# A change to a kernel

A Trainium2 kernel in Tile for eight cores. Each change is traced through the code before it is run; then its result is given, and at the end why.

## The inputs

From the reference program:

~~~python
D_MODEL = 1024
BATCH = 1
SEQ = 256
DEPTH = 1
N_META = 16
S5_GROUP = 16
S5_GROUPS = 32
S5_WIDTH = S5_GROUP * S5_GROUPS
S5_STATE = 64
DT_MIN = 0.001
DT_MAX = 0.1
HG_HEADS = 4
HG_HEAD_DIM = 128
HG_WIDTH = HG_HEADS * HG_HEAD_DIM
CHUNK = 64
N_BRANCH = 2
IN_WIDTH = S5_WIDTH + 4 * HG_WIDTH + N_BRANCH * D_MODEL
IN_SPLITS = (S5_WIDTH, S5_WIDTH + HG_WIDTH, S5_WIDTH + 2 * HG_WIDTH,
             S5_WIDTH + 3 * HG_WIDTH, S5_WIDTH + 4 * HG_WIDTH)
N_EXPERTS = 32
TOP_K = 4
D_EXPERT = D_MODEL
SWIGLU_ALPHA = 1.702
SWIGLU_LIMIT = 7.0
MOE_BLOCK = 256
EPS = 1e-6
kernel_name = "hybrid_s5_hgrn2_moe_meta"
~~~

The reference program's inputs, by name, type and shape, before any split over the cores:

~~~text
x: bfloat16 [1, 256, 1024]
meta_tokens: bfloat16 [16, 1024]
norm1_gain: bfloat16 [1, 1024]
w_in: bfloat16 [1, 1024, 4608]
s5_lambda_re: bfloat16 [1, 32, 64]
s5_lambda_im: bfloat16 [1, 32, 64]
s5_log_dt: bfloat16 [1, 32]
s5_b_re: bfloat16 [1, 32, 64, 16]
s5_b_im: bfloat16 [1, 32, 64, 16]
s5_c_re: bfloat16 [1, 32, 16, 64]
s5_c_im: bfloat16 [1, 32, 16, 64]
s5_d: bfloat16 [1, 32, 16]
s5_w_glu: bfloat16 [1, 512, 512]
hgrn_lb_logits: bfloat16 [2, 512]
hgrn_norm_gain: bfloat16 [1, 512]
w_branch_s5: bfloat16 [1, 512, 1024]
w_branch_hgrn: bfloat16 [1, 512, 1024]
w_out: bfloat16 [1, 1024, 1024]
norm2_gain: bfloat16 [1, 1024]
w_router: bfloat16 [1, 1024, 32]
b_router: bfloat16 [1, 32]
w_gate_up: bfloat16 [1, 32, 1024, 2048]
b_gate_up: bfloat16 [1, 32, 2048]
w_down: bfloat16 [1, 32, 1024, 1024]
b_down: bfloat16 [1, 32, 1024]
final_norm_gain: bfloat16 [1024]
~~~

## The kernel

This version passes the check below. Parts that the changes do not touch are left out, as marked.

~~~python
import contextlib
import math
import numpy as np
import concourse.bass as bass
from concourse import mybir
ALL = ("core_a", "core_b", "hbm")
F32 = mybir.dt.float32
BF16 = mybir.dt.bfloat16
I32 = mybir.dt.int32
U8 = mybir.dt.uint8
AF = mybir.ActivationFunctionType
OP = mybir.AluOpType
AX = mybir.AxisListType
CAP = 64
REST = 256 - CAP
RING1 = 11
RING2 = 4
T = 272
MAGIC = 12582912.0
TWO_PI = 6.2831845
SEGS = ((64, 0), (32, 512), (32, 768))
NSEG = len(SEGS)
GATHER = dict(repeat="R (q s) f -> S (R q) s f", sizes={"s": 8})
def input_shard_spec():
    return {
        "w_gate_up": (None, ALL, None, None),
        "w_down": (None, ALL, None, None),
        "b_gate_up": (None, ALL, None),
        "s5_lambda_re": (None, ALL, None),
        "s5_lambda_im": (None, ALL, None),
        "s5_log_dt": (None, ALL),
        "s5_b_re": (None, ALL, None, None),
        "s5_b_im": (None, ALL, None, None),
        "s5_c_re": (None, ALL, None, None),
        "s5_c_im": (None, ALL, None, None),
        "s5_d": (None, ALL, None),
        "s5_w_glu": (None, None, ALL),
        "w_branch_s5": (None, None, ALL),
        "w_branch_hgrn": (None, None, ALL),
        "w_out": (None, None, ALL),
        "hgrn_norm_gain": (None, ALL),
        "norm2_gain": (None, None),
        "w_router": (None, ALL, None),
    }
def _tables():
    p = np.arange(128)
    f = {}
    f["bmask"] = np.stack([(g == 2 * j + p // 64) for j in range(2) for g in range(4)], 1)
    f["cmaskC"] = np.stack([((p // 16) == 2 * j + g) for j in range(2) for g in range(2)], 1)
    f["cmask"] = np.stack([(p // 32 == c) for c in range(4)], 1)
    off, cols, o = {}, [], 0
    for k, v in f.items():
        off[k] = (o, o + v.shape[1])
        o += v.shape[1]
        cols.append(v.astype(np.float32))
    f32 = np.concatenate(cols, 1)
    return f32, off
def kernel(tc, ins, outs):
    nc = tc.nc
    out = outs[0]
    f32np, foff = _tables()
    t_f32 = nc.inline_tensor(f32np, name="tab_f32")
    V, S, G, PE, SP = nc.vector, nc.scalar, nc.gpsimd, nc.tensor, nc.sync
    def act(out, in_, func, **kw):
        return S.activation(out, in_, func, **kw)
    def tt(out, a, b, op, eng=None):
        return (eng or V).tensor_tensor(out=out, in0=a, in1=b, op=op)
    def ts(out, a, s1, s2, op0, op1=None, eng=None):
        if op1 is None:
            return (eng or V).tensor_scalar(out=out, in0=a, scalar1=s1, scalar2=None, op0=op0)
        return (eng or V).tensor_scalar(out=out, in0=a, scalar1=s1, scalar2=s2, op0=op0, op1=op1)
    def stt(out, a, s, b, op0, op1, **kw):
        return V.scalar_tensor_tensor(out=out, in0=a, scalar=s, in1=b, op0=op0, op1=op1, **kw)
    es = contextlib.ExitStack()
    with es:
        cp = es.enter_context(tc.sbuf_pool(name="const", bufs=1))
        wp = es.enter_context(tc.sbuf_pool(name="wts", bufs=RING1))
        pp = es.enter_context(tc.psum_pool(name="ps", bufs=8))
        def ct(shape, dt, name):
            return cp.tile(shape, dt, name=name)
        def ps(shape, name, dt=F32):
            return pp.tile(shape, dt, name=name, tag="ps")
        y1all = ct([64, 8, 256], BF16, "y1all")
        p2all = ct([128, 8, 256], BF16, "p2all")
        mall = ct([128, 8, 256], BF16, "mall")
        h1all = ct([128, 8, 256], BF16, "h1all")
        lgall = ct([128, 8, 66], F32, "lgall")
        rsall = [ct([128, 8, 2 * w], BF16, f"rsall{q}") for q, (w, _) in enumerate(SEGS)]
        h2all = [ct([128, 8 + 2 * (q == NSEG - 1), w + 2], F32, f"h2all{q}") for q, (w, _) in enumerate(SEGS)]
        exch = [y1all, p2all, mall, h1all, *rsall, *h2all, lgall]
        es.enter_context(tc.manual_schedule())
        cc = es.enter_context(
            tc.collective(
                replica_groups=[list(range(8))], shared_outs=[t[:] for t in exch], sems=5 + 2 * NSEG
            )
        )
        S.preload_act_table_set("exp_and_others")
        tcol = ct([128, T], F32, "tcol")
        G.iota(tcol[:], pattern=[[1, T]], base=0, channel_multiplier=0, allow_small_or_imprecise_dtypes=True)
        pcol = ct([128, 1], F32, "pcol")
        G.iota(pcol[:], pattern=[[0, 1]], base=0, channel_multiplier=1, allow_small_or_imprecise_dtypes=True)
        xr = ct([128, 2, 1024], BF16, "xr")
        xin = ins["x"][0].rearrange("(t p) c -> t p c", p=128)
        SP.dma_start(out=xr[:, 0], in_=xin[0])
        cf = ct([128, f32np.shape[1]], F32, "cf")
        SP.dma_start(out=xr[:, 1], in_=xin[1])
        wo = ct([128, 8, 128], BF16, "wo")
        SP.dma_start(out=wo[:], in_=ins["w_out"][0].rearrange("(p s) c -> p s c", s=8))
        gq = ct([20, 128], BF16, "gq")
        S.dma_start(out=gq[16:18], in_=ins["s5_lambda_re"][0].rearrange("(j g) p -> j (g p)", j=2))
        S.dma_start(out=gq[18:20], in_=ins["s5_lambda_im"][0].rearrange("(j g) p -> j (g p)", j=2))
        xm = ct([16, 1024], BF16, "xm")
        S.dma_start(out=xm[:], in_=ins["meta_tokens"][:, :])
        S.dma_start(out=gq[0:8], in_=ins["norm1_gain"][0].rearrange("(k p) -> k p", p=128))
        S.dma_start(out=gq[8:16], in_=ins["norm2_gain"][0].rearrange("(k p) -> k p", p=128))
        ldq = ct([2, 2], BF16, "ldq")
        G.dma_start(out=ldq[:], in_=ins["s5_log_dt"][0].rearrange("(j g) -> j g", j=2))
        wglu = ct([64, 8, 64], BF16, "wglu")
        G.dma_start(out=wglu[:], in_=ins["s5_w_glu"][0].rearrange("(p s) c -> p s c", s=8))
        G.dma_start(out=cf[:], in_=t_f32[:, :])
        pid = SP.partition_id()
        pidv = V.partition_id()
        hd = (pid // 2) * 128
        own = pid * 64
        oth = hd + 64 - (pid % 2) * 64
        def C(name):
            a, b = foff[name]
            return cf[:, a:b]
        esA = contextlib.ExitStack()
        sp = esA.enter_context(tc.sbuf_pool(name="work", bufs=1))
        def wt(shape, dt, name, tag=None):
            return sp.tile(shape, dt, name=name, tag=tag or name)
        wi = wt([128, 8, 768], BF16, "wi", tag="wi")
        win = ins["w_in"][0].rearrange("(k p) c -> p k c", p=128)
        segs = [
            (0, own, 64),
            (64, 2048 + own, 64),
            (256, 1024 + hd, 128),
            (128, 512 + hd, 128),
            (640, 1536 + oth, 64),
            (704, 1536 + own, 64),
            (384, 2560 + pid * 128, 128),
            (512, 3584 + pid * 128, 128),
        ]
        br = ct([128, 2, 16], BF16, "br")
        bi = ct([128, 2, 16], BF16, "bi")
        cr_ = ct([64, 64], BF16, "cr_")
        ci_ = ct([64, 64], BF16, "ci_")
        lbq = ct([2, 128], BF16, "lbq")
        for i, (c0, src, n) in enumerate(segs):
            SP.dma_start(out=wi[:, :, c0 : c0 + n], in_=win[:, :, bass.ds(src, n)])
            if i == 2:
                SP.dma_start(out=br[:], in_=ins["s5_b_re"][0].rearrange("(j g) p h -> (g p) j h", j=2))
                SP.dma_start(out=bi[:], in_=ins["s5_b_im"][0].rearrange("(j g) p h -> (g p) j h", j=2))
            if i == 4:
                SP.dma_start(out=cr_[:], in_=ins["s5_c_re"][0].rearrange("g h p -> (g h) p"))
                SP.dma_start(out=ci_[:], in_=ins["s5_c_im"][0].rearrange("g h p -> (g h) p"))
            if i == 2:
                SP.dma_start(out=lbq[:], in_=ins["hgrn_lb_logits"][:, bass.ds(hd, 128)])
        hown = ct([128, 2, 128], BF16, "hown")
        wb = ct([128, 8, 128], BF16, "wb")
        SP.dma_start(out=wb[0:64], in_=ins["w_branch_s5"][0].rearrange("(p s) c -> p s c", s=8))
        SP.dma_start(out=wb[64:128], in_=ins["w_branch_hgrn"][0].rearrange("(p s) c -> p s c", s=8))
        wr = ct([128, 32], BF16, "wr")
        g2o = ct([128, 1], BF16, "g2o")
        row = ct([1, 160], BF16, "row")
        gfbr = ct([128, 160], BF16, "gfbr")
        gfo, brt = gfbr[:, 0:128], gfbr[:, 128:160]
        bgu = ct([8, 4, 256], BF16, "bgu")
        bdn = ct([32, 128], BF16, "bdn")
        pidg = G.partition_id()
        def late_loads():
            G.dma_start(out=wr[:], in_=ins["w_router"][0])
            G.dma_start(out=row[:, 128:160], in_=ins["b_router"][0].rearrange("(o c) -> o c", o=1))
            G.dma_start(out=bgu[:], in_=ins["b_gate_up"][0].rearrange("e (j r) -> j e r", j=8))
            o = 0
            for w, c in SEGS:
                sl = bass.ds(pidg * w + c, w)
                G.dma_start(out=bdn[:, o : o + w], in_=ins["b_down"][0][:, sl])
                G.dma_start(out=row[:, o : o + w], in_=ins["final_norm_gain"][sl].rearrange("(o c) -> o c", o=1))
                o += w
        stream, slots = [], []
        def paced(dst, src):
            d = SP.dma_start(out=dst, in_=src)
            if len(stream) >= 4:
                tc.add_manual_dep(
                    d.ins,
                    stream[-4].ins.name,
                    mybir.DependencyInfo(mybir.DependencyClass.Sync, mybir.DependencyReason.DATA),
                    reason="pace",
                )
            stream.append(d)
        def load_slot(i, pool, tag):
            e, q = divmod(i, 6)
            w = pool.tile([128, 4096], BF16, name="w", tag=tag)
            if q < 4:
                v = w[:].rearrange("p (k c) -> p k c", k=2)
                for k in range(2):
                    r = 256 * q + 128 * k
                    for h in range(2):
                        c = slice(1024 * h, 1024 * h + 1024)
                        paced(v[:, k, c], ins["w_gate_up"][0, e, r : r + 128, c])
            elif e < 3:
                v = w[:].rearrange("p (j c) -> p j c", j=4)
                for j in range(4):
                    r = 512 * (q - 4) + 128 * j
                    paced(v[:, j, :], ins["w_down"][0, e, r : r + 128, :])
            else:
                v = w[:].rearrange("p (j c) -> p j c", j=8)
                src = ins["w_down"][0, e].rearrange("(j p) c -> p j c", p=128)
                if q == 4:
                    pieces = [(a, a + 2, 0, 512) for a in range(0, 8, 2)]
                else:
                    pieces = [(0, 4, 0, 256), (4, 8, 0, 256), (0, 4, 256, 512), (4, 6, 256, 512), (6, 8, 256, 512)]
                for a, b, c, d in pieces:
                    paced(v[:, a:b, c:d], src[:, a:b, 512 * (q - 4) + c : 512 * (q - 4) + d])
            slots.append(v)
        for i in range(RING1):
            load_slot(i, wp, "w")
        identb = ct([128, 128], BF16, "identb")
        ones = ct([128, 128], BF16, "ones")
        eps = ct([128, 1], F32, "eps")
        rmask = ct([128, T], F32, "rmask")
        warm = ct([128, 512], BF16, "warm")
        V.memset(ones[:], 1.0)
        V.memset(warm[:], 0.0)
        V.memset(eps[:], 1e-6)
        quarter = ct([128, 1], F32, "quarter")
        V.memset(quarter[:], 0.25)
        V.memset(rmask[:], 1.0)
        V.memset(rmask[:, 0:1], 0.0)
        V.memset(rmask[:, 16:272].rearrange("p (c l) -> p c l", l=32)[:, :, 0:1], 0.0)
        ssq = ct([128, 3], F32, "ssq")
        V.memset(ssq[:], 1.0)
        mhalf = ct([128, 3], F32, "mhalf")
        mone = ct([128, 3], F32, "mone")
        V.memset(mhalf[:], -0.5)
        V.memset(mone[:], -1.0)
        pm = ct([2, 1], BF16, "pm")
        ts(pm[:], pcol[0:2], -2.0, 1.0, OP.mult, OP.add)
        ts(identb[:], tcol[:, 0:128], pcol[:], None, OP.is_equal)
        def warm_at(tile_, n):
            w = tile_[:].rearrange("p a b -> p (a b)")
            for _ in range(n):
                PE.matmul(w, ones[:], warm[:], start=True, stop=True)
        def warm_pe(n):
            w_ps = ps([128, 512], "w_ps")
            for _ in range(n):
                PE.matmul(w_ps[:], ones[:], warm[:], start=True, stop=True)
        warm_pe(5)
        ldb = ct([2, 2, 64], BF16, "ldb")
        V.tensor_copy(out=ldb[:], in_=ldq[:].unsqueeze(2).to_broadcast([2, 2, 64]))
        gt_ps = ps([128, 22], "gt_ps", BF16)
        PE.transpose(gt_ps[:, 0:20], gq[:], identb[0:20, 0:20])
        PE.transpose(gt_ps[:, 20:22], ldb[:].rearrange("p g c -> p (g c)"), identb[0:2, 0:2])
        g12 = ct([128, 22], F32, "g12")
        warm_pe(7)
        lr, li, ldt = g12[:, 16:18], g12[:, 18:20], g12[:, 20:22]
        junk = wt([128, 1024], BF16, "junk", tag="x2b")
        junk2 = wt([128, 1024], BF16, "junk2", tag="x2a")
        s_ = {}
        def sm(name, n=2):
            s_[name] = wt([128, n], F32, "s5_" + name)
            return s_[name][:]
        dt, x_, th, e_, tx = sm("dt"), sm("x"), sm("th"), sm("e"), sm("tx")
        tu, nn, tri, trs = sm("tu"), sm("nn"), sm("tri", 6), sm("trs", 6)
        tur = tri[:, 0:2]
        sinw, cosw, shw = trs[:, 0:2], trs[:, 2:4], trs[:, 4:6]
        r1 = ct([128, 3], F32, "r1")
        act(junk[:], xr[:, 0], AF.Square, accum_out=ssq[:, 0:1])
        S.copy(out=g12[:], in_=gt_ps[:])
        act(dt, ldt, AF.Exp)
        act(junk[0:16], xm[:], AF.Square, accum_out=ssq[0:16, 2:3])
        stt(junk2[:], xr[:, 1], 1.0, xr[:, 1], OP.mult, OP.mult, accum_out=ssq[:, 1:2])
        m_, m2, rec, lrr, lii = sm("m"), sm("m2"), sm("rec"), sm("lrr"), sm("lii")
        lam_ops = [
# ... lines 277 to 312 left out
            act(ph[:, j, :], tcol[:], AF.Copy, scale=tur[:, j : j + 1])
            act(ph[:, 2 + j, :], tcol[:], AF.Identity, scale=tur[:, j : j + 1], bias=quarter[:])
        em1 = sm("em1")
        ts(em1, e_, 1.0, None, OP.add, eng=G)
        tt(em1, em1, tx, OP.mult, eng=G)
        rr = sm("rr")
        ts(rr, em1, 1.0, None, OP.add, eng=G)
        nr = sm("nr")
        tt(nr, em1, cosw, OP.mult, eng=G)
        sh2 = sm("sh2")
        tt(sh2, shw, shw, OP.mult, eng=G)
        ts(sh2, sh2, -2.0, None, OP.mult, eng=G)
        tt(nr, sh2, nr, OP.add, eng=G)
        ni = sm("ni")
        tt(ni, rr, sinw, OP.mult, eng=G)
        a1, a2, cre, cim = sm("a1"), sm("a2"), sm("cre"), sm("cim")
        a3, a4 = sm("a3"), sm("a4")
        tt(a1, nr, lrr, OP.mult, eng=G)
        tt(a2, ni, lii, OP.mult, eng=G)
        tt(a3, ni, lrr, OP.mult, eng=G)
        tt(a4, nr, lii, OP.mult, eng=G)
        tt(cre, a1, a2, OP.add, eng=G)
        tt(cim, a3, a4, OP.subtract, eng=G)
        bbr = wt([128, 2, 16], F32, "bbr")
        bbi = wt([128, 2, 16], F32, "bbi")
        tmpb = wt([128, 2, 16], F32, "tmpb")
        tmpc = wt([128, 2, 16], F32, "tmpc")
        def b16(a):
            return a.unsqueeze(2).to_broadcast([128, 2, 16])
        tt(tmpb[:], bi[:], b16(cim), OP.mult, eng=G)
        tt(bbr[:], br[:], b16(cre), OP.mult, eng=G)
        tt(bbr[:], bbr[:], tmpb[:], OP.subtract, eng=G)
        tt(tmpc[:], br[:], b16(cim), OP.mult, eng=G)
        tt(bbi[:], bi[:], b16(cre), OP.mult, eng=G)
        tt(bbi[:], bbi[:], tmpc[:], OP.add, eng=G)
        bd = wt([128, 2, 2, 64], BF16, "bd")
        bm = C("bmask").rearrange("p (j g) -> p j g", j=2)
        for j in range(2):
            for c, src in enumerate((bbr, bbi)):
                tt(
                    bd[:, j, c, :].rearrange("p (g h) -> p g h", g=4),
                    src[:, j, :].unsqueeze(1).to_broadcast([128, 4, 16]),
                    bm[:, j, :].unsqueeze(2).to_broadcast([128, 4, 16]),
                    OP.mult,
                    eng=G,
                )
        dsk = ct([64, 1], BF16, "dsk")
        G.dma_start(out=dsk[:], in_=ins["s5_d"][0].rearrange("g (h o) -> (g h) o", o=1))
        hgain = ct([128, 1], BF16, "hgain")
        G.dma_start(out=hgain[64:128, :], in_=ins["hgrn_norm_gain"][0].rearrange("(c o) -> c o", o=1))
        cx = wt([64, 2, 4, 64], BF16, "cx")
        for c, src in enumerate((cr_, ci_)):
            tt(
                cx[:, c],
                src[:].unsqueeze(1).to_broadcast([64, 4, 64]),
                C("cmaskC")[0:64].unsqueeze(2).to_broadcast([64, 4, 64]),
                OP.mult,
                eng=G,
            )
        asb = wt([128, 2, 128], BF16, "asb")
        G.memset(asb[:], 0.0)
        xg = wt([128, 8, T], BF16, "xg")
        tps = [ps([128, 2, T], "tp", BF16) for _ in range(4)]
        for i, (n, lo) in enumerate(((128, 16), (128, 144), (16, 0))):
            for k in range(8):
                src = xn[:, i, 128 * k : 128 * k + 128] if n == 128 else xnm[:, 128 * k : 128 * k + 128]
                PE.transpose(tps[k // 2][:, k % 2, lo : lo + n], src, identb[0:n, 0:n])
        for k in range(4):
            act(xg[:, k], tps[k // 2][:, k % 2], AF.Copy, scale=g12[:, k : k + 1])
        for k in (4, 6):
            tt(
                xg[:, k : k + 2], tps[k // 2][:],
                g12[:, k : k + 2].unsqueeze(2).to_broadcast([128, 2, T]), OP.mult,
            )
        ts(pn[:], ph[:], MAGIC, MAGIC, OP.add, OP.subtract)
        tt(ph[:], ph[:], pn[:], OP.subtract)
        def proj(c0, m, lo, name, p=None, ks=range(8)):
            p = p if p is not None else ps([m, T - lo], name)[:]
            for k in ks:
                PE.matmul(p, wi[:, k, c0 : c0 + m], xg[:, k, lo:T], start=(k == 0), stop=(k == 7))
            return p
        uo = proj(0, 128, 0, "uo")
        uT = wt([64, T], BF16, "uT")
        S.copy(out=uT[:], in_=uo[0:64, :])
        tab = wt([128, 4, T], F32, "tab")
        act(tab[:], ph[:], AF.Sin, scale=TWO_PI)
        S.preload_act_table_set("exp_and_others")
        tabb = wt([128, 4, 256], BF16, "tabb")
        lbt = ct([128, 5], F32, "lbt")
        bt_ps = ps([64, 4, 128], "bt_ps", BF16)
        for j in range(2):
            for c in range(2):
                PE.transpose(bt_ps[:, 2 * j + c, :], bd[:, j, c, :], identb[:])
        bt = wt([64, 4, 128], BF16, "bt")
        V.tensor_copy(out=bt[:], in_=bt_ps[:])
        f_ps = proj(256, 128, 0, "f_ps", ks=range(2))
        bu = []
        for i in range(4):
            b = ps([128, T], "bu")
            PE.matmul(b[:], bt[:, i, :], uT[:], start=True, stop=True)
            bu.append(b)
        lb_ps = ps([128, 1], "lb_ps")
        PE.matmul(lb_ps[:], lbq[:], pm[:], start=True, stop=True)
        act(lbt[:, 1:2], lb_ps[:], AF.Tanh, scale=0.5)
        proj(256, 128, 0, "f_ps", f_ps, range(2, 8))
        W = [wt([128, 4, T], F32, "W0", tag="bigA"), wt([128, 4, T], F32, "W1", tag="bigB")]
        for j in range(2):
            cj, sj = tab[:, 2 + j, :], tab[:, j, :]
            tt(W[j][:, 0], bu[2 * j][:], cj, OP.mult)
            tt(W[j][:, 1], bu[2 * j + 1][:], sj, OP.mult)
            tt(W[j][:, 0], W[j][:, 0], W[j][:, 1], OP.add, eng=G)
            tt(W[j][:, 2], bu[2 * j + 1][:], cj, OP.mult)
            tt(W[j][:, 3], bu[2 * j][:], sj, OP.mult)
            tt(W[j][:, 2], W[j][:, 2], W[j][:, 3], OP.subtract, eng=G)
        G.tensor_copy(out=tabb[:], in_=tab[:, :, 16:])
        thf = wt([128, T], F32, "thf")
        act(thf[:], f_ps, AF.Tanh, scale=0.5)
        tho = wt([128, 256], F32, "tho")
        act(tho[64:128], uo[64:128, 16:], AF.Tanh, scale=0.5)
        sgo = wt([128, 256], F32, "sgo")
        q_ps = proj(128, 128, 16, "q_ps")
        qT = wt([128, 256], F32, "qT")
        thq = wt([128, 256], F32, "thq")
        act(thq[:], q_ps, AF.Tanh, scale=0.5)
        ts(lbt[:, 2:3], lbt[:, 1:2], -0.25, 0.25, OP.mult, OP.add)
        ts(lbt[:, 3:4], lbt[:, 2:3], -1.0, 1.0, OP.mult, OP.add)
        ts(lbt[:, 4:5], lbt[:, 2:3], -1.0, None, OP.mult)
        fT = wt([128, T], F32, "fT")[:]
        kT = wt([128, T], F32, "kT")[:]
        ts(fT, thf[:], lbt[:, 2:3], lbt[:, 3:4], OP.mult, OP.add)
        ts(kT, thf[:], lbt[:, 4:5], lbt[:, 2:3], OP.mult, OP.add, eng=G)
        stt(sgo[64:128], tho[64:128], 1.0, uo[64:128, 16:], OP.add, OP.mult)
        stt(qT[:], thq[:], 1.0, q_ps, OP.add, OP.mult)
        zz = [wt([128, 2, T], BF16, "zz0"), wt([128, 2, T], BF16, "zz1")]
        for j in range(2):
            rb = rr[:, j : j + 1].to_broadcast([128, T])
            for c in range(2):
                V.tensor_tensor_scan(
                    out=zz[j][:, c], data0=rb, data1=W[j][:, 2 * c], initial=0.0, op0=OP.mult, op1=OP.add
                )
        v_ps = ps([128, 3, 128], "v_ps")
        for i, (n, lo) in enumerate(((128, 16), (128, 144), (16, 0))):
            for k in range(8):
                PE.matmul(
                    v_ps[0:n, i, :], xg[:, k, lo : lo + n], wi[:, k, 640:768],
                    start=(k == 0), stop=(k == 7),
                )
        vn = wt([128, 3, 128], BF16, "vn")
        S.copy(out=vn[:, 0:2], in_=v_ps[:, 0:2])
        S.copy(out=vn[0:16, 2], in_=v_ps[0:16, 2])
        g_ps = ps([128, 2, 256], "g_ps")
        for i in range(2):
            proj(384 + 128 * i, 128, 16, "g", g_ps[:, i, :])
        ct_ps = ps([128, 4, 64], "ct_ps", BF16)
        for c in range(2):
            for j in range(2):
                PE.transpose(
                    ct_ps[:, 2 * c + j, :],
                    cx[:, c, 2 * j : 2 * j + 2, :].rearrange("p a b -> p (a b)"),
                    identb[0:64, 0:64],
                )
        ctr = wt([128, 2, 64], BF16, "ctr")
        nct = wt([128, 4, 64], BF16, "nct")
        S.copy(out=ctr[:], in_=ct_ps[:, 0:2, :])
        S.mul(nct[:], ct_ps[:], -1.0)
        gth = wt([128, 2, 256], F32, "gth")
        act(gth[:], g_ps[:], AF.Tanh, scale=0.5)
        hgt = wt([128, 9, T], F32, "hgt", tag="wi")
        lf, bT, e1, e2, exq, exk, exb, ro = (hgt[:, i, :] for i in range(8))
        S.preload_act_table_set("natural_log_exp_and_others")
        act(lf, fT, AF.Ln)
        late_loads()
        pr = [wt([128, 4, 256], BF16, "pr0"), wt([128, 4, 256], BF16, "pr1")]
        y_ps = ps([64, 256], "y_ps")
        n = 0
        for j in range(2):
            cj, sj = tabb[:, 2 + j, :], tabb[:, j, :]
            zr, zi = zz[j][:, 0, 16:], zz[j][:, 1, 16:]
            tt(pr[j][:, 0], zr, cj, OP.mult)
            tt(pr[j][:, 1], zi, sj, OP.mult)
            tt(pr[j][:, 2], zr, sj, OP.mult)
            tt(pr[j][:, 3], zi, cj, OP.mult)
            for q, w in enumerate((ctr[:, j], nct[:, j], nct[:, 2 + j], nct[:, 2 + j])):
                PE.matmul(y_ps[:], w, pr[j][:, q, :], start=(n == 0), stop=(n == 7))
                n += 1
        xo_ps = ps([128, 2, 128], "xo_ps", BF16)
        G.tensor_copy(out=hown[:], in_=xr[:, :, bass.ds(pidg * 128, 128)])
        for t in range(2):
            PE.transpose(xo_ps[:, t, :], hown[:, t, :], identb[:])
        xoT = ct([128, 256], BF16, "xoT")
        S.copy(out=xoT[:].rearrange("p (t c) -> p t c", t=2), in_=xo_ps[:])
        wrf = ct([128, 32], F32, "wrf")
        V.tensor_copy(out=g2o[:], in_=g12[:, bass.ds(pidv + 8, 1)])
        tt(wrf[:], wr[:], g2o[:].to_broadcast([128, 32]), OP.mult)
        usb = ct([128, 128], BF16, "usb")
        ts(usb[:], tcol[:, 0:128], pcol[:], None, OP.is_gt)
        am = ct([128, 4, 32], U8, "am")
        stt(
            am[:], tcol[:, 0:128].rearrange("p (c l) -> p c l", c=4), pcol[:],
            C("cmask").unsqueeze(2).to_broadcast([128, 4, 32]), OP.is_ge, OP.mult,
        )
        bone = ct([8, 8, CAP], BF16, "bone")
        V.tensor_copy(out=bone[:], in_=identb[0:8, 0:8].unsqueeze(2).to_broadcast([8, 8, CAP]))
        warm_pe(16)
        vb = wt([128, 2, 4, 128], BF16, "vb", tag="x4")
        for t in range(2):
            tt(
                vb[:, t],
                vn[:, t, :].unsqueeze(1).to_broadcast([128, 4, 128]),
                C("cmask").unsqueeze(2).to_broadcast([128, 4, 128]),
                OP.mult,
                eng=G,
            )
        V.tensor_tensor_scan(out=bT, data0=rmask[:], data1=lf, initial=0.0, op0=OP.mult, op1=OP.add)
        b3 = bT[:, 16:].rearrange("p (c l) -> p c l", l=32)
        e13 = e1[:, 0:256].rearrange("p (c l) -> p c l", l=32)
        tt(e13, b3, b3[:, :, 15:16].to_broadcast([128, 8, 32]), OP.subtract)
        ts(e1[:, 0:256], e1[:, 0:256], 80.0, -80.0, OP.min, OP.max)
        tt(
            e2[:, 16:].rearrange("p (c l) -> p c l", l=32),
            b3[:, :, 31:32].to_broadcast([128, 8, 32]), b3, OP.subtract, eng=G,
        )
        tt(e2[:, 0:16], bT[:, 15:16].to_broadcast([128, 16]), bT[:, 0:16], OP.subtract, eng=G)
        act(exq[:, 0:256], e1[:, 0:256], AF.Exp)
        act(exk[:, 0:256], e1[:, 0:256], AF.Exp, scale=-1.0)
        yf = wt([64, 256], F32, "yf")
        yc = wt([64, 256], F32, "yc")
        y3 = wt([64, 256], F32, "y3")
        stt(yf[:], uT[:, 16:], dsk[:], y_ps[:], OP.mult, OP.add)
        ts(yc[:], yf[:], -7.4, None, OP.max)
        tt(y3[:], yc[:], yc[:], OP.mult)
        ts(y3[:], y3[:], 0.044715, 1.0, OP.mult, OP.add)
        tt(y3[:], y3[:], yc[:], OP.mult)
        act(y3[:], y3[:], AF.Exp, scale=-2.0 * math.sqrt(2.0 / math.pi))
        act(y3[:], y3[:], AF.Ln, bias=1.0)
        act(y3[:], y3[:], AF.Exp, scale=-1.0)
        act(e2, e2, AF.Exp)
        act(exb[:, 0:256], bT[:, 16:], AF.Exp)
        qd = wt([128, 256], BF16, "qd")
        kd = wt([128, 256], BF16, "kd")
        qi = wt([128, 256], BF16, "qi")
        ko = wt([128, T], BF16, "ko")
        tt(qd[:], qT[:], exq[:, 0:256], OP.mult)
        tt(kd[:], kT[:, 16:], exk[:, 0:256], OP.mult)
        p1 = wt([64, 256], BF16, "p1")
        tt(p1[:], yf[:], y3[:], OP.mult)
        tt(ko[:], kT, e2, OP.mult)
        cc.remote_dma_broadcast_einops(y1all[:], p1[:], remote_sem=cc.sems[0], **GATHER)
        cc.wait_inc(cc.sems[0], 16, acquire=[y1all[:]])
        tt(qi[:], qT[:], exb[:, 0:256], OP.mult, eng=G)
        a_ps = ps([128, 2, 128], "a_ps")
        for t in range(2):
            sl = slice(128 * t, 128 * t + 128)
            PE.matmul(a_ps[:, t], kd[:, sl], qd[:, sl], start=True, stop=True)
        kot_ps = ps([128, 3, 128], "kot_ps", BF16)
        PE.transpose(kot_ps[:, 0, :], ko[:, 16:144], identb[:])
        PE.transpose(kot_ps[:, 1, :], ko[:, 144:272], identb[:])
        PE.transpose(kot_ps[0:16, 2, :], ko[:, 0:16], identb[:])
        kot = wt([128, 3, 128], BF16, "kot")
        S.copy(out=kot[0:16, 2, :], in_=kot_ps[0:16, 2, :])
        S.copy(out=kot[:, 0:2, :], in_=kot_ps[:, 0:2, :])
        for t in range(2):
            V.copy_predicated(out=asb[:, t, :], mask=am[:].rearrange("p c l -> p (c l)"), data=a_ps[:, t])
        kvm = ps([128, 128], "kvm")
        PE.matmul(kvm[:], kot[0:16, 2, :], vn[0:16, 2, :], start=True, stop=True)
        kvs = []
        for t in range(2):
            kv = ps([128, 4, 128], "kv")
            PE.matmul(
                kv[:].rearrange("p c e -> p (c e)"), kot[:, t, :],
                vb[:, t].rearrange("p c e -> p (c e)"), start=True, stop=True,
            )
            kvs.append(kv)
        st = wt([128, 8, 128], F32, "st", tag="bigA")
        sb = wt([128, 8, 128], BF16, "sb", tag="x2b")
        V.tensor_copy(out=st[:, 0], in_=kvm[:])
        exb3 = exb[:, 0:256].rearrange("p (c l) -> p c l", l=32)
        o_ps = ps([128, 256], "o_ps")
        for t in range(2):
            PE.matmul(
                o_ps[:, 128 * t : 128 * t + 128], vn[:, t, :], asb[:, t, :],
                start=(t == 0), stop=False, skip_group_check=True,
            )
        z_ps = ps([64, 256], "z_ps")
        zc = wt([64, 256], F32, "zc")
        def step(c):
            stt(st[:, c + 1], st[:, c], exb3[:, c, 31:32], kvs[c // 4][:, c % 4], OP.mult, OP.add)
        def inter(c):
            S.copy(out=sb[:, c], in_=st[:, c] if c else kvm[:])
            PE.matmul(
                o_ps[:, 32 * c : 32 * c + 32], sb[:, c], qi[:, 32 * c : 32 * c + 32],
                start=False, stop=(c == 7), skip_group_check=True,
            )
        for c in range(5):
            step(c)
            warm_pe(1)
            inter(c)
        for r in range(8):
            PE.matmul(z_ps[:], wglu[:, r, :], y1all[:, r, :], start=(r == 0), stop=(r == 7))
        for c in range(5, 8):
            if c < 7:
# ... lines 614 to 631 left out
        for h in (slice(0, 64), slice(64, 128)):
            cc.remote_dma_broadcast_einops(p2all[h], p2[h], remote_sem=cc.sems[1], **GATHER)
        cc.wait_inc(cc.sems[1], 32, acquire=[p2all[:]])
        warm_pe(12)
        bs_ps = ps([128, 256], "bs_ps")
        bh_ps = ps([128, 256], "bh_ps")
        for r in range(8):
            PE.matmul(bs_ps[:], wb[0:64, r, :], p2all[0:64, r, :], start=(r == 0), stop=(r == 7))
        for r in range(8):
            PE.matmul(bh_ps[:], wb[64:128, r, :], p2all[64:128, r, :], start=(r == 0), stop=(r == 7))
        mg = wt([128, 256], BF16, "mg")
        stt(gth[:, 0], gth[:, 0], 1.0, bs_ps[:], OP.add, OP.mult)
        stt(gth[:, 1], gth[:, 1], 1.0, bh_ps[:], OP.add, OP.mult)
        tt(mg[:], gth[:, 0], gth[:, 1], OP.add)
        cc.remote_dma_broadcast_einops(mall[:], mg[:], remote_sem=cc.sems[2], **GATHER)
        cc.wait_inc(cc.sems[2], 16, acquire=[mall[:]])
        esA.close()
        sp = es.enter_context(tc.sbuf_pool(name="work2", bufs=1, reuse_waits="tile"))
# ... lines 650 to 656 left out
        for r in range(8):
            PE.matmul(dt_ps[:], wo[:, r, :], mall[:, r, :], start=(r == 0), stop=(r == 7))
        h1T = wt([128, 256], F32, "h1T")
        stt(h1T[:], dt_ps[:], 0.5, xoT[:], OP.mult, OP.add)
# ... lines 661 to 668 left out
        for t in range(2):
            for r in range(8):
                PE.matmul(
                    dh_ps[:, t, :], mall[:, r, 128 * t : 128 * t + 128], wo[:, r, :],
                    start=(r == 0), stop=(r == 7),
                )
        lgm = wt([128, 66], F32, "lgm")
        V.tensor_copy(out=lgm[:], in_=lg_ps[:].rearrange("p t c -> p (t c)"))
        cc.remote_dma_broadcast_einops(lgall[:], lgm[:], remote_sem=cc.sems[4], repeat="R p f -> S p R f")
        h1o = wt([128, 256], BF16, "h1o")
        stt(
            h1o[:], dh_ps[:].rearrange("p t c -> p (t c)"), 0.5,
            hown[:].rearrange("p t c -> p (t c)"), OP.mult, OP.add,
        )
        cc.remote_dma_broadcast_einops(h1all[:], h1o[:], remote_sem=cc.sems[3], repeat="R p f -> S p R f")
        cc.wait_inc(cc.sems[4], 16, acquire=[lgall[:]])
        cc.wait_inc(cc.sems[3], 16, acquire=[h1all[:]])
        bg_ps = ps([128, 3, 2, 8], "bg_ps", BF16)
        for e in range(3):
# ... lines 688 to 699 left out
        V.tensor_reduce(
            out=lgs[:].rearrange("p t c -> p (t c)"),
            in_=lgall[:].rearrange("p r x -> p x r"),
            axis=AX.X, op=OP.add,
        )
# ... lines 705 to 744 left out
        xe = wt([128, 8, 4, CAP], BF16, "xe")
        h13 = h1all[:].rearrange("p r (t c) -> p r t c", t=2)
        for k in range(8):
            x_ps = ps([128, 4 * CAP], "x_ps")
            for t in range(2):
                rhs = sel[:, t].rearrange("p e c -> p (e c)")
                PE.matmul(x_ps[:], h13[:, k, t, :], rhs, start=(t == 0), stop=(t == 1))
            dst = xe[:, k].rearrange("p e c -> p (e c)")
            if k % 2:
                act(dst, x_ps[:], AF.Copy, scale=g12[:, 8 + k : 9 + k])
            else:
                ts(dst, x_ps[:], g12[:, 8 + k : 9 + k], None, OP.mult)
        ct_ps2 = ps([128, 4], "ct_ps2")
        for t in range(2):
# ... lines 759 to 776 left out
        for q, (w, c) in enumerate(SEGS):
            b = 128 // w
            hv = h1all[:, c // 128 : (c + 8 * w) // 128].rearrange("p k (t b c) -> p k t b c", t=2, b=b)
            for t in range(2):
                V.tensor_copy(
# ... lines 782 to 806 left out
        def bias_terms():
            bt_ps2 = ps([128, 2, 128], "bt_ps2")
            for t in range(2):
                PE.matmul(bt_ps2[:, t, :], wlT[:, t, :], bdn[:], start=True, stop=True)
            for q, (w, _) in enumerate(SEGS):
                o = (0, 64, 96)[q]
                V.tensor_copy(out=h1s[q][:, 1], in_=bt_ps2[:, :, o : o + w])
        def gate_up(e, middle):
# ... lines 815 to 818 left out
            for k in range(8):
# ... lines 820 to 822 left out
                for j in range(8):
                    for q, dst in enumerate((g, u)):
                        PE.matmul(
                            dst[:, j, :], w[:, q, 128 * j : 128 * j + 128], xe[:, k, e, :],
                            start=(k == 0 and j == 0), stop=(k == 7), skip_group_check=True,
                        )
            ga = sp.tile([128, 8, CAP], F32, name="ga")
            up = sp.tile([128, 8, CAP], F32, name="up")
            th_ = sp.tile([128, 8, CAP], F32, name="th_")
            hd_ = sp.tile([128, 8, CAP], BF16, name="hd_", bufs=2)
            tmps.append((ga, up, th_))
            for q, (dst, src) in enumerate(((ga, g), (up, u))):
                b = bgT[:, e, q, :].unsqueeze(2).to_broadcast([128, 8, CAP])
                tt(dst[:], src[:], b, OP.add)
                if q == 0:
                    ts(ga[:], ga[:], 7.0, None, OP.min)
# ... lines 839 to 843 left out
        def gate_up_last(middle):
# ... lines 845 to 867 left out
            ga = sp.tile([128, 8, CAP], F32, name="ga")
            up = sp.tile([128, 8, CAP], F32, name="up")
            th_ = sp.tile([128, 8, CAP], F32, name="th_")
            hd_ = sp.tile([128, 8, CAP], BF16, name="hd_", bufs=2)
# ... lines 872 to 887 left out
        def overflow(fb, cpt, tmp):
            groups = [(a, min(128, REST - a)) for a in range(0, REST, 128)]
            def flat(tile_, n):
                return tile_[:].rearrange("p a b c -> p (a b c)")[:, 0:n]
            s0 = flat(selw, 2 * REST).rearrange("p (t c) -> p t c", t=2)
            sl2 = flat(sel, 2 * REST).rearrange("p (t c) -> p t c", t=2)
            cw2 = flat(sel0, 512).rearrange("p (q t c) -> p q t c", q=2, t=2)
            xe2 = p2all[:, :, 0:REST]
            hd2 = wt([128, 8, REST], BF16, "hd2")
            ga2, up2, th2 = (x[:].rearrange("p a b -> p (a b)")[:, 0:REST] for x in tmp)
            ye2 = wt([128, 2, 256], BF16, "ye2")
            wq = mall[:]
            rke = wt([128, 2, 2], F32, "rke")
            hk = wt([128, 256], BF16, "hk")
# ... lines 902 to 904 left out
            with tc.For_i(0, 4, 1) as e:
# ... lines 906 to 917 left out
                with tc.For_i(0, 8, 1) as k:
                    xp = fb[:, 0:REST]
                    V.tensor_copy(out=hk[:].unsqueeze(1), in_=h1all[:, bass.ds(k, 1), :])
                    V.tensor_copy(out=gk[:], in_=g12[:, bass.ds(k + 8, 1)])
                    for t in range(2):
                        PE.matmul(xp, hk[:, 128 * t : 128 * t + 128], sl2[:, t], start=(t == 0), stop=(t == 1))
                    ts(xe2[:, bass.ds(k, 1), :], xp.unsqueeze(1), gk[:], None, OP.mult)
                with tc.For_i(0, 8, 1) as j:
# ... lines 926 to 932 left out
                    gu2 = [fb[:, 0:REST], fb[:, REST : 2 * REST]]
                    for q, dst in enumerate(gu2):
                        for k in range(8):
                            w = wq[:, k, :].rearrange("p (c two) -> p two c", two=2)[:, q, :]
                            PE.matmul(dst, w, xe2[:, k, :], start=(k == 0), stop=False)
                        PE.matmul(
                            dst,
                            bge[:].rearrange("p (r two) -> p two r", two=2)[:, q, :],
                            bj[:],
# ... lines 942 to 967 left out
        class Down:
            def __init__(self, e, hd_):
                self.e, self.hd, self.tmp = e, hd_, tmps[-1]
            def mm(self):
                yT = self.yT = ps([128, 8, CAP], "yT")
                for j in range(8):
                    w = slots[6 * self.e + 4 + j // 4][:, j % 4, :]
                    for m in range(8):
                        PE.matmul(
                            yT[:, m, :], w[:, 128 * m : 128 * m + 128], self.hd[:, j, :],
                            start=(j == 0 and m == 0), stop=(j == 7), skip_group_check=True,
                        )
                self.ys = sp.tile([128, 8, CAP], BF16, name="ys")
                V.tensor_copy(out=self.ys[:, 0:4], in_=yT[:, 0:4])
                S.copy(out=self.ys[:, 4:8], in_=yT[:, 4:8])
            def tr(self):
                lo = CAP * (self.e % 2)
                ty = self.ty = ps([128, 8, 128], "ty", BF16)
                for m in range(8):
                    PE.transpose(ty[lo : lo + CAP, m, :], self.ys[:, m, :], identb[:])
                yv = yes[self.e // 2][lo : lo + CAP].rearrange("p (m c) -> p m c", m=8)
                V.tensor_copy(out=yv[:, 0:4], in_=ty[lo : lo + CAP, 0:4])
                S.copy(out=yv[:, 4:8], in_=ty[lo : lo + CAP, 4:8])
        def acc(q, t):
            return accs[(q, t)][:]
        def combine(pair, ye, q, first, last):
            w, c = SEGS[q]
            for t in range(2):
                if first:
                    accs[(q, t)] = ps([128, 8 * w], "acc")
                PE.matmul(
                    acc(q, t), cw[:, pair, t, :], ye[:, c : c + 8 * w],
                    start=first, stop=last, skip_group_check=True,
                )
# ... lines 1002 to 1015 left out
            def weights(q, js):
                for j in js:
                    for m in range(ms[q]):
                        PE.matmul(
                            yT[q][:, m, :], slots[22 + q][:, j, 128 * m : 128 * m + 128], hd_[:, j, :],
                            start=(j == 0 and m == 0), stop=(j == 7), skip_group_check=True,
                        )
            def turn(q):
                for m in range(ms[q]):
                    PE.transpose(ty[q][CAP:128, m, :], ys[q][:, m, :], identb[:])
                o = 512 * q
                yv = ye[CAP:128, o : o + 128 * ms[q]].rearrange("p (m c) -> p m c", m=ms[q])
                S.copy(out=yv, in_=ty[q][CAP:128, 0 : ms[q]])
            def tokens(js):
                for j in js:
                    PE.matmul(
                        yc[CAP:128, :], hd_[:, j, :], slots[23][:, j, 256:512], start=(j == 0), stop=(j == 7)
                    )
# ... lines 1034 to 1048 left out
        def send_part(q):
            w, _ = SEGS[q]
            part = wt([128, 8, 2, w], BF16, f"part{q}", tag=("ga", "th_", "up")[q])
            for t in range(2):
                src = acc(q, t).rearrange("p (s c) -> p s c", s=8)
                (V.tensor_copy if t == (q < 2) else S.copy)(out=part[:, :, t, :], in_=src)
            cc.remote_dma_broadcast_einops(
                rsall[q][:], part[:].rearrange("p s t c -> p s (t c)"),
                remote_sem=cc.sems[5 + q], rearrange="R p S f -> S p R f",
            )
        D = [Down(0, gate_up(0, {}))]
# ... lines 1060 to 1066 left out
        D.append(Down(3, gate_up(3, {4: D[2].mm, 6: D[2].tr})))
        for q in range(NSEG):
            combine(0, yes[0], q, True, False)
        S.preload_act_table_set("natural_log_exp_and_others")
# ... lines 1071 to 1074 left out
        def red(q, t):
            return r_ps[q][:, t, :] if q == 1 else r_ps[q][t][:]
        def partials(q):
            w = SEGS[q][0]
            cc.wait_inc(cc.sems[5 + q], 16, acquire=[rsall[q][:]])
            terms = [h1s[q][:, i].rearrange("p t c -> p (t c)") for i in range(2)]
            terms += [rsall[q][:, c, :] for c in range(8)]
            if q == 1:
                dsts = [(r_ps[q][:].rearrange("p t c -> p (t c)"), 0, 2 * w)]
            else:
                dsts = [(red(q, t), w * t, w) for t in range(2)]
            for dst, o, n in dsts:
                for i in range(10):
                    PE.matmul(
                        dst, identb[:], terms[i][:, o : o + n], start=(i == 0), stop=(i == 9),
                    )
        def message(q):
# ... lines 1092 to 1100 left out
            if q == 1:
                tt(hv, r_ps[q][:], g.unsqueeze(1).to_broadcast([128, 2, w]), OP.mult)
            cc.remote_dma_broadcast_einops(
                h2all[q][:, 0:8], ms2[q][:], remote_sem=cc.sems[5 + NSEG + q], repeat="R p f -> S p R f"
            )
        partials(0)
# ... lines 1107 to 1113 left out
        for q, (w, _) in enumerate(SEGS):
            cc.wait_inc(cc.sems[5 + NSEG + q], 16, acquire=[h2all[q][:, 0:8]])
            w2 = SEGS[2][0]
            dst = h2all[2][:, 8 + q, w2 : w2 + 2] if q < 2 else ss3[:]
            V.tensor_reduce(
                out=dst, in_=h2all[q][:, :, w : w + 2].rearrange("p r x -> p x r"), axis=AX.X, op=OP.add
            )
        act(r3[:], ss3[:], AF.Ln, scale=1.0 / 1024, bias=eps[:])
        act(r3[:], r3[:], AF.Exp, scale=-0.5)
        ot = wt([128, 2, 1024], BF16, "ot", tag="ex")
        for t in range(2):
            for q in (0, 2, 1):
                w, c = SEGS[q]
                dst = ot[:, t, c : c + 8 * w].rearrange("p (r c) -> p r c", r=8)
                src = h2all[q][:, 0:8, 0:w].bitcast(BF16)[:, :, w * t : w * t + w]
                if q == 1:
                    act(dst, src, AF.Copy, scale=r3[:, t : t + 1])
                else:
                    ts(dst, src, r3[:, t : t + 1], None, OP.mult)
                if q != 2:
                    sl = slice(512 * q, 512 * q + 512)
                    SP.dma_start(out=out[0, 128 * t : 128 * t + 128, sl], in_=ot[:, t, sl])
~~~

## The check

Each version is built for the chip and then run in the instruction-level simulator with its race detector on. The run must end, and the outputs must be finite and agree with the reference within bounds. A version can fail by a data race, a semaphore race, a deadlock, NaN or inf, wrong values, a read of memory that it has not written, or a refusal by the build. The simulator fills memory that was never written with NaN and refuses most reads of bytes that still belong to an earlier tile. Tile gives a tile its slot at its first write; tiles of one tag take their slots in the order in which the code first writes them, while other ready work may be reordered; a deadlock over slots is found when the kernel is built.

## Change 1, to the kernel above

~~~diff
--- before.py
+++ after.py
@@ -2,6 +2,7 @@
 import math
 import numpy as np
 import concourse.bass as bass
+from concourse.libnrt import PhysicalAddress, get_dma_mask_from_physical, logical_to_physical_core_id
 from concourse import mybir
 ALL = ("core_a", "core_b", "hbm")
 F32 = mybir.dt.float32
@@ -87,11 +88,12 @@
         lgall = ct([128, 8, 66], F32, "lgall")
         rsall = [ct([128, 8, 2 * w], BF16, f"rsall{q}") for q, (w, _) in enumerate(SEGS)]
         h2all = [ct([128, 8 + 2 * (q == NSEG - 1), w + 2], F32, f"h2all{q}") for q, (w, _) in enumerate(SEGS)]
-        exch = [y1all, p2all, mall, h1all, *rsall, *h2all, lgall]
+        vx = ct([128, 3, 128], BF16, "vx")
+        exch = [vx, y1all, p2all, mall, h1all, *rsall, *h2all, lgall]
         es.enter_context(tc.manual_schedule())
         cc = es.enter_context(
             tc.collective(
-                replica_groups=[list(range(8))], shared_outs=[t[:] for t in exch], sems=5 + 2 * NSEG
+                replica_groups=[list(range(8))], shared_outs=[t[:] for t in exch], sems=6 + 2 * NSEG
             )
         )
         S.preload_act_table_set("exp_and_others")
@@ -123,6 +125,14 @@
         hd = (pid // 2) * 128
         own = pid * 64
         oth = hd + 64 - (pid % 2) * 64
+        def swap(dst, src, sem):
+            for arm in tc.SwitchCoreId([mybir.EngineType.Pool], n=128):
+                peer = PhysicalAddress.from_phys(logical_to_physical_core_id(arm.logical ^ 1))
+                cc.remote_dma(
+                    dst, src, remote_sem=cc.sems[sem], pid=peer.pnc, routing_id=peer.rid,
+                    dma_engine_mask=get_dma_mask_from_physical(arm.pa.phys, peer.phys),
+                )
+            cc.wait_inc(cc.sems[sem], 16, acquire=[dst])
         def C(name):
             a, b = foff[name]
             return cf[:, a:b]
@@ -460,6 +470,7 @@
         vn = wt([128, 3, 128], BF16, "vn")
         S.copy(out=vn[:, 0:2], in_=v_ps[:, 0:2])
         S.copy(out=vn[0:16, 2], in_=v_ps[0:16, 2])
+        swap(vx[:].rearrange("p a b -> p (a b)"), vn[:].rearrange("p a b -> p (a b)"), 11)
         g_ps = ps([128, 2, 256], "g_ps")
         for i in range(2):
             proj(384 + 128 * i, 128, 16, "g", g_ps[:, i, :])
~~~

### Trace

1. The hunks, in order.
- Import of `PhysicalAddress`, `get_dma_mask_from_physical` and `logical_to_physical_core_id`: names only.
- New constant tile `vx`, [128, 3, 128] BF16, 3·128·2 = 768 bytes a partition. It goes to the front of `exch`, hence into `shared_outs`; `sems=5 + 2 * NSEG` becomes `sems=6 + 2 * NSEG`.
- New function `swap(dst, src, sem)`: a Pool switch over 128 core ids, one `cc.remote_dma` per arm, then `cc.wait_inc(cc.sems[sem], 16, acquire=[dst])`.
- One call after the two `S.copy` lines into `vn`: source is all of `vn` flattened to [128, 384], destination all of `vx`, semaphore index 11.

2. Names. `mybir` is imported in the line after the new import, and `mybir.EngineType.Pool` is looked up only when `swap` is called. `swap` uses `cc` and `tc`, both bound by then. `vx` is made in the same scope. No name is used before it is bound.

3. Semaphores. NSEG = 3, so the old count is 5 + 6 = 11, indices 0 to 10. The uses printed are `cc.sems[0]` (y1all), `[1]` (p2all), `[2]` (mall), `[3]` (h1all), `[4]` (lgall), `[5 + q]` = 5, 6, 7 and `[5 + NSEG + q]` = 8, 9, 10. The new count is 12 and the new index is 11. Does another exchange increment 11? None printed does, so the new wait cannot be met by other traffic, and the index is in range.

4. Value of the wait. For core 0 the arm computes 0 ^ 1 = 1, and core 1 computes 0; core 6 pairs with 7 and 7 with 6. Each core therefore sends once and receives once. Only one arm runs per core, although 128 arms are written. The wait is for 16. The Trainium skill's page on DMA bandwidth and descriptors gives 16 as a DMA's full completion count, and warns that an intermediate count does not tell which bytes landed. One incoming transfer and a wait for 16 agree, provided `remote_dma` follows that rule; its body is not printed.

5. Could the pair wait in a cycle? Sending needs `vn`, which needs `v_ps`, `xg` and `wi`. None of those needs a peer's data. Before the call Pool issues the `bd`, `cx`, `asb` and `W` work, which depends on local loads and on PE and ACT results from earlier lines. Each core can send before it receives, because the send precedes `cc.wait_inc` in `swap`. On every core the exchange comes before the first broadcast of `y1all`. No cycle shows.

6. `vx` as destination. Is anything else writing or reading it? It is a tile of the `const` pool, with its own name as default tag and bufs=1, and no later line names it outside `exch` and the swap. Its only local access is the `acquire`. The peer's write meets no reader and no other writer, so there is nothing for it to race with. Nothing downstream uses `vx`, so it cannot alter an output value either.

7. Operand shapes. `vx[:].rearrange("p a b -> p (a b)")` and the same for `vn` are both [128, 384] BF16, contiguous, partitions on dim 0. Both are SBUF; no PSUM is involved, and the dtypes match, so there is no cast. The growth of 768 bytes is small and a full space total cannot be formed from the printed parts.

8. Source bytes: who wrote each part of `vn` before the swap? The tile is `vn = wt([128, 3, 128], BF16, "vn")`, with no memset in the printed lines. Its writers are:
- `S.copy(out=vn[:, 0:2], in_=v_ps[:, 0:2])`: 128 partitions, columns 0 to 255.
- `S.copy(out=vn[0:16, 2], in_=v_ps[0:16, 2])`: partitions 0 to 15, columns 256 to 383.

The loop that fills `v_ps` shows why: its trips use n = 128, 128 and 16, and the last writes only `v_ps[0:16, 2, :]`, the sixteen meta tokens. So `vn[16:128, 2, :]`, 112 partitions of 256 bytes, has no writer.

9. Does some other tile lend those bytes a value? `wt` uses tag = name = "vn", and no other printed `wt` call gives tag "vn". The `work` pool has bufs=1, so this slot has one tile. Its bytes at partitions 16 to 127 of row 2 are therefore unwritten, filled with NaN by the simulator.

10. Did the kernel read those bytes before the change? The old readers are `vn[0:16, 2, :]` in the `kvm` matmul, `vn[:, t, :]` with t = 0 and 1 in the `vb` multiply, and the same slices in the `o_ps` matmul. All stay inside the written region. The swap is the first access to `vn[16:128, 2, :]`.

11. Does the transfer really cover them? The source is `vn[:]` flattened, 384 columns on 128 partitions, with no slice of row 2. Each core's arm reads them, so the fault does not hinge on a schedule: ordering after both copies still leaves 112 × 128 elements unwritten. If the simulator only moved the fill along, the NaN would land in `vx` and stop there, as step 6 shows; the outputs would then be untouched. The check, however, names a read of memory that the version has not written as a failure in itself.

12. The call's other neighbours. The next PE work, the `g_ps` projections, touches neither `vn` nor `vx`. Pool's next work in code order is `late_loads`, then the `hown` copy and the `vb` multiply, which only reads `vn`; a read beside the outgoing read of `vn` is harmless.

13. Weighing. Semaphore, pairing, shape and destination close on the printed code. The remaining finding is certain on every schedule: the swap reads 112 partitions of row 2 of `vn` that nothing writes. It is met as soon as a core issues the transfer, before any output. The expected failure is an unwritten read; NaN reported on the way is the less likely label, and a pass is possible only if a remote copy's source is not examined.

Verdict before the run: it reads memory that it has not written, or goes out of bounds (chance of passing: 17 in 100).

### Result

The version read memory that it had not written, or went out of bounds.

~~~text
concourse.bass_interp.WorkerFailure: Worker process crashed during simulation: 3 (exit code 1), 5 (exit code 1), 8 (exit code 1)
Worker 3 raised RuntimeError: Attempt to read data for sbuf tensor vn_534 (id: 122) accessed memory that's partially uninitialized
(The other workers' errors are in this exception's `raised`, and on stderr.)
~~~

## Trying a fix

Step 8 found it: `vn_534` in worker 3's message is the tile `vn`, "partially uninitialized" because `vn[16:128, 2]` has no writer before `swap` reads all 384 columns. The repair must write row 2 before `S.copy` fills its sixteen meta rows; the whole-tile exchange then stays.

~~~diff
--- before.py
+++ after.py
@@ -469,4 +469,5 @@
                 )
         vn = wt([128, 3, 128], BF16, "vn")
+        G.memset(vn[:, 2], 0.0)
         S.copy(out=vn[:, 0:2], in_=v_ps[:, 0:2])
         S.copy(out=vn[0:16, 2], in_=v_ps[0:16, 2])
~~~

The memset covers row 2 on 128 partitions, and the later copy into `vn[0:16, 2]` overlaps it, so Tile keeps their order. All 384 columns are then written before the send, and no space is added. Pool waits for nothing new. The risk left is a second fault behind the first: the count of 16 that `swap` announces, or its routing, was never reached by the failing run. A pass is the likelier result. Chance of passing: 77 in 100.

The patched version passed the check.

The run confirms that `vn` is now fully written before the send and that the count of 16 is met on every core in the simulator. It does not check the routing by value, since no printed line reads `vx`. The patched version was not run on a chip. The patch cures the read and keeps the whole exchange. The copy into `vn[0:16, 2]` now also waits for the memset on Pool. The zeros left in `vn[16:128, 2]` are padding that only the send reads. "The repair must write row 2" is too strong: separate sends of the written parts would also avoid the read.

## Why change 1 failed

The deciding rule is the check's own: a version can fail by reading memory that it has not written, even where no output depends on it. It applies to the source of a remote copy too, and both copies finishing first does not help. The passing kernel was protected by its slice, since it reads row 2 only as `vn[0:16, 2, :]`.

On a chip the failing version would likely carry leftover bytes into the unwritten part of `vx`. No printed line reads `vx`, so no output would change (not run).

The trace in hindsight. The forecast before the failing run was right, by the true cause. Step 8 decided it by listing the writers of `vn`, and step 11 tied the read to the send. The result closes step 13's doubt whether a remote copy's source is examined.

Step 4 rested on the unseen body of `remote_dma`; the patched version's pass bears out its count of 16, because every announced count is waited for at the end of the kernel. Step 13 is therefore too strong in saying that semaphore and pairing close on the printed code. Step 5 gives a false reason in "because the send precedes `cc.wait_inc`": by default that call executes nothing and holds no engine, so its place after the send is not what lets a core send first. It only declares a count, for which this core's later accesses of `vx` would wait; the conclusion of no cycle is unaffected. Step 6 is likewise loose in calling the `acquire` a local access of `vx`, since it accesses nothing; its conclusion stands.

To carry over. When a change sends a whole tile that earlier code read only in slices, compare the send's extent with the union of the tile's writes, partition ranges included.
